# A change to a kernel

A Trainium2 kernel in raw Bass. Each change is traced through the code before it is run; then its result is given, and at the end why.

## The inputs

From the reference program:

~~~python
D_MODEL = 1024
BATCH = 1
SEQ = 512
DEPTH = 4
CTX_LEN = 256
GRID_W = 64
N_MIXERS = 3
WIDTH = D_MODEL
POOL_WINDOWS = (2, 4, 8, 16)
N_POOL_GROUPS = 4
POOL_GROUP = WIDTH // N_POOL_GROUPS
HEAD_DIM = 64
N_HEADS = WIDTH // HEAD_DIM
WIN_ROWS_MAX = 8
WIN_COLS = 16
CONV_WIDTH = 3
EPS = 1e-6
N_POOL_LAYERS = (DEPTH + 2) // 3
N_NA_LAYERS = (DEPTH + 1) // 3
N_CONV_LAYERS = DEPTH // 3
DEPTH_2 = 2
AXIS_DIM = HEAD_DIM // 2
ATTN_WIDTH = D_MODEL // 2
N_Q_HEADS = ATTN_WIDTH // HEAD_DIM
N_KV_HEADS = N_Q_HEADS // 4
KV_WIDTH = N_KV_HEADS * HEAD_DIM
FOURIER_WIDTH = D_MODEL // 4
FOURIER_GROUP = 64
N_FOURIER_GROUPS = FOURIER_WIDTH // FOURIER_GROUP
GMLP_WIDTH = D_MODEL // 4
GMLP_HEAD = 64
N_GMLP_HEADS = GMLP_WIDTH // GMLP_HEAD
CHUNK = 128
Q_BLOCK = 128
MIX_WIDTH = ATTN_WIDTH + FOURIER_WIDTH + GMLP_WIDTH
IN_WIDTH = ATTN_WIDTH + 2 * KV_WIDTH + FOURIER_WIDTH + 2 * GMLP_WIDTH
D_FF = 4 * D_MODEL
ROPE_THETA = 10000.0
_drawn_inputs = setup_inputs
def setup_inputs(seed=0):
    out = dict(first_inputs(seed))
    for name, value in second_inputs(seed + 1).items():
        if name != "x":
            out[name + "_2"] = value
    return out
def setup_inputs(seed=0):
    import zlib
    import numpy as np
    out = dict(_drawn_inputs(seed))
    spreads = {}
    factors = {'ctx': 2.821,
     'norm_g': 4.098,
     'ada_b': 3.607,
     'na_rpb': 8.0,
     'conv_db': 8.0,
     'final_g': 2.781,
     'ctx_2': 5.621,
     'norm1_g_2': 8.0,
     'norm2_g_2': 4.55,
     'q_norm_g_2': 8.0,
     'k_norm_g_2': 8.0,
     'gmlp_v_g_2': 8.0,
     'b_spatial_2': 8.0}
    for name, (base, spread) in spreads.items():
        noise = np.random.default_rng([zlib.crc32(name.encode()), seed]).standard_normal(out[name].shape)
        drawn = base * np.exp(spread * noise) if base else spread * noise
        out[name] = __import__('jax').numpy.asarray(drawn.astype(out[name].dtype))
    for name, factor in factors.items():
        out[name] = (out[name] * factor).astype(out[name].dtype)
    return out
~~~

## The kernel

This version passes the check below. Parts that the changes do not touch are left out, as marked.

~~~python
from contextlib import ExitStack
import numpy as np
from concourse import mybir
P = 128
D = 1024
KT = D // P
TX, TC = 512, 256
TT = TX + TC
NT = TT // P
EPS = 1e-6
F32 = mybir.dt.float32
F32R = mybir.dt.float32r
# ... lines 13 to 15 left out
GRID_W, ROWS, WIN = 64, 8, 16
NDR = 2 * 8 - 1
NDC = 2 * WIN - 1
NHEADS_NA = 16
PADL = 8
UX, UC = 0, TX + 2 * PADL
UW = TX + TC + 4 * PADL
# ... lines 23 to 26 left out
NA_BIAS_W = 5 * P
N_SECT = 24
DMA_SCRATCH = 2048
GELU_C = 0.7978845608028654
GELU_A = 0.044715
SECT0 = [0, 3, 6, 9, 12, 18]
ON_DVE = 6
CTX_SECT = {0, 1, 2, 3, 4} | set(range(12, 18)) | {18, 19}
class Step:
    def __init__(self, kind, T=None, m=None, src=None, ev=None, part=None, pair=None, grp=None, layer=None, sect=None,
                 nxT=0, k=None, g=None, c=None, x0=None, what=None, half=None, qt=None, st=None, eb=None, nk=None,
                 first=False, na=False, col=None, tile=None, q0=None, n0=None, nn=None, in_end=None, has_turn=False, late=False,
                 after=()):
        self.kind, self.T, self.m, self.src, self.ev, self.part, self.pair = kind, T, m, src, ev, part, pair
        self.grp, self.layer, self.sect, self.nxT, self.k, self.g, self.c = grp, layer, sect, nxT, k, g, c
        self.x0, self.what, self.half, self.qt, self.st, self.eb, self.nk = x0, what, half, qt, st, eb, nk
        self.first, self.na, self.col, self.tile, self.q0, self.n0, self.nn = first, na, col, tile, q0, n0, nn
        self.in_end, self.has_turn, self.after, self.late = in_end, has_turn, list(after), late
        self.turn, self.w, self.ada = None, None, []
        self.pt, self.reader, self.scores, self.trans, self.of, self.in_turn = 0, self, None, None, None, False
# ... lines 47 to 53 stand in the diff
        return None
    if s.kind in ("gtrans", "four1") or (s.kind == "unit" and s.ev in ACT_ONLY):
        return "act"
    return "dve"
def plan():
    steps = []
    ada_queue = [(s, k) for s in range(N_SECT) for k in range(KT)]
    results = []
    def add(kind, **a):
        s = Step(kind, **a)
        s.i = len(steps)
        steps.append(s)
        return s
    owed = [0]
    def with_ada(s, n=1):
        owed[0] += n
        for _ in range(min(2, owed[0]) if n else 0):
            if ada_queue:
                s.ada.append(ada_queue.pop(0))
                owed[0] -= 1
                if s.ada[-1] == (SECT0[4] - 1, KT - 1):
                    s.swap = True
                    break
    def half_unit(src, ev, T, part, m=0, **a):
        return add("unit" if part else "upart", src=src, ev=ev, T=T, m=m, part=part, has_turn=True, **a)
    def full(src, ev, T, m=0, after=(), chunks=1, **a):
        s = add("unit", src=src, ev=ev, T=T, m=m, part=None, has_turn=True, **a)
        s.after = list(after)
        if ev == "xupd" and m == KT - 1:
# ... lines 83 to 88 stand in the diff
        add("sq0", k=k, T=TT, x0=0)
# ... lines 90 to 100 stand in the diff
            add("cond_rows", k=0).after = [red]
        back = add("back", T=T)
        if g == 0:
            add("gain", g=g, T=T, sect=sect)
# ... lines 105 to 120 stand in the diff
                add("sq0", k=m, T=TC, x0=TX)
        y = []
        for half in range(2):
            for mm in range(4):
                m = half * 4 + mm
# ... lines 126 to 142 stand in the diff
        sc[n] = add("scores", na=True, pair=n // 8, half=n % 8 // 4, qt=n % 4, st=0, eb=n % 2, n0=n, nk=len(NA_CHUNKS[n % 4]))
        sc[n].after = [q, k]
    def na_trans(n):
        tr[n] = add("trans", na=True, eb=n % 2, col=n % 2 * P, nk=len(NA_CHUNKS[n % 4]), qt=n % 4)
# ... lines 147 to 149 left out
        soft[n] = add("soft", na=True)
        soft[n].scores, soft[n].trans = sc.get(n + 1), tr.get(n)
# ... lines 152 to 156 left out
        mm.after = [soft[n + 1], vt]
# ... lines 158 to 165 left out
    vt.after = [made["v"]]
    for n in range(n_steps):
# ... lines 168 to 170 left out
        if n + 1 < n_steps:
            src = cur if i == 7 else made
# ... lines 173 to 185 left out
        if i == 0 and t:
            vt = add("vtrans")
            vt.after = [made["v"]]
        if i == 7:
# ... lines 190 to 210 stand in the diff
        back.reader.back = back
    for L in range(2):
# ... lines 213 to 219 stand in the diff
            hn = add("hnorm", T=t, what=kind, m=m, layer=L, st=0)
            hn.after = [u]
            back = add("back", T=t)
            if kind == "sgv":
# ... lines 224 to 228 left out
        units = [("sk", 0, TT)] + [("sq", m, T) for m in range(4)] + [("v", 0, TT)]
        units += [("sf", 0, T), ("sf", 1, T), ("su", 0, T), ("su", 1, T), ("sgv", 0, T), ("sgv", 1, T)]
        hn_of = {}
        for j, (e, m, t) in enumerate(units):
# ... lines 233 to 241 stand in the diff
                if todo is not None:
                    hn_of[todo.what, todo.m] = head_steps(todo)
                if e == "sf" and m == 0:
                    vt = add("vtrans")
# ... lines 246 to 256 left out
        def four1():
            if four:
                m, n0 = four.pop(0)
# ... lines 260 to 262 left out
        hn.after = [last_in]
# ... lines 264 to 271 left out
        back = add("back", T=T)
        four1()
        back.reader = hn_of["sgv", 1] = add("gnorm", T=T, m=1, layer=L)
        back.reader.back = back
# ... lines 276 to 293 left out
        sc, tr, pv_of, soft = {}, {}, {}, {}
# ... lines 295 to 334 left out
            if values is not None:
                s_pv_out(values, tr[n])
        for n in (len(todo) - 2, len(todo) - 1) if both else (len(todo) - 4, len(todo) - 2):
            mm = s_pv(n)
# ... lines 339 to 353 stand in the diff
    for s in steps:
        if s.kind == "upart":
            s.turn, s.w = turn, w
        elif s.kind == "unit":
            if s.ev == "poolmix":
# ... lines 359 to 364 stand in the diff
            s.turn = turn
            turn += 1
        elif s.has_turn:
            s.turn = turn
            turn += 1
        elif s.idle:
            s.idle = turn
        elif s.in_turn:
            s.turn = turn
        elif s.of is not None:
# ... lines 375 to 381 stand in the diff
    a = d = 0
    for s in steps:
        s.a0, s.d0 = a, d
        a += ends_in(s) == "act"
        d += ends_in(s) == "dve"
        s.a1, s.d1 = a, d
    return steps, w, results
def build_blocks(nc, A, out):
    steps, n_units, results = plan()
    with ExitStack() as ctx:
        at = [DMA_SCRATCH + 128]
# ... lines 393 to 398 left out
        Xx = sb("x_lat", [P, KT, TX])
        xc_at = at[0]
        Xc = sb("x_ctx", [P, KT, TC])
        BIAS = [sb(f"bias{n}", [P, NA_BIAS_W], F32, xc_at + n * NA_BIAS_W * 4) for n in range(3)]
# ... lines 403 to 409 left out
        T = []
# ... lines 411 to 414 left out
        T1, T2, T3, T4 = T
        IDN, ONES, BONES, PERM = (sb(n, [P, P]) for n in ("ident", "ones", "head_ones", "rope_swap"))
        CS = sb("dft64", [P, 2 * P])
        MOD = sb("modulation", [P, N_SECT, 2, KT])
# ... lines 419 to 425 left out
        GA = sb("gain_cols", [P, 2, KT])
        ST = sb("softmax_stats", [P, 2, 8])
        EPSC, SQT = sb("eps", [P, 1]), sb("sqrt_tmp", [P, 1])
        RMS = sb("rms", [P, 2 * NT])
# ... lines 430 to 456 left out
        EX = [T4, T2]
# ... lines 458 to 461 left out
        PS = ctx.enter_context(nc.psum_tensor("turns", [P, 2, 1024], F32))
        SP_ = ctx.enter_context(nc.psum_tensor("scores", [P, 2, 1024], F32))
        def sem(name):
            return ctx.enter_context(nc.semaphore(name))
        raw_landed = [sem(f"raw_landed{n}") for n in range(2)]
        w_rounded, w_split = sem("w_rounded"), sem("w_split")
        ada_landed = [sem(f"ada_landed{n}") for n in range(2)]
        ada_done = sem("ada_done")
        crow_in, crow_tanh, crow_made = sem("cond_rows_in"), sem("cond_rows_tanh"), sem("cond_rows_made")
        cond_in = sem("cond_in")
        adx_in = [sem(f"ada_first_in{n}") for n in range(2 * KT)]
        turn_mm = sem("turn_mm")
        score_mm = [sem(f"score_mm{n}") for n in range(2)]
        act_done, dve_done = sem("act_done"), sem("dve_done")
        for_dve, for_act = sem("piece_for_dve"), sem("piece_for_act")
        act_own, dve_own = sem("act_own"), sem("dve_own")
# ... lines 478 to 483 stand in the diff
            if s.kind == "unit":
                turn_of_w[s.w] = s.turn
        step_of_turn = {s.turn: s for s in steps if s.has_turn and s.kind != "upart"}
# ... lines 487 to 492 stand in the diff
        first_ctx2 = [s for s in by_kind["sq0"] if s.x0 == TX][0]
        na_norm_end = [s for s in by_kind["ntile"] if s.g == 1][-1]
        four_first = [s for s in by_kind["four1"] if s.m == 0 and s.n0 == 0]
        sk_steps = [s for s in by_kind["unit"] if s.ev == "sk"]
        def segs(t):
            return [(0, TX)] if t == TX else [(0, TX), (TX, TC)]
# ... lines 499 to 503 left out
            return ap.rearrange("p (r b c) -> p b r c", b=4, r=ROWS, c=WIN)[:, q0 // P:q0 // P + 2]
        def paired(ap):
            return ap.rearrange("p (b r c) -> p b r c", b=2, r=ROWS, c=WIN)
# ... lines 507 to 514 stand in the diff
            sp.dma_start(CV[:], A["cond"]).then_inc(cond_in, 16)
            sp.dma_start(Xx[:], A["xT"].rearrange("(k p) t -> p k t", p=P)).then_inc(x_in, 16)
            sp.dma_start(Xc[:], A["ctxT"].rearrange("(k p) t -> p k t", p=P)).then_inc(x_in, 16)
            for dst, src in ((ONES, "ones"), (IDN, "ident"), (BONES, "bones"), (PERM, "perm"), (CS, "dft64"), (ADAB, "adab"),
                             (NG, "normg"), (PSC, "psc"), (CW, "cw"), (HG, "hg"), (EDGE, "edge")):
                sp.dma_start(dst[:], A[src]).then_inc(consts_in, 16)
            for n in range(2 * KT):
                sp.dma_start(ADX[n], A["adapack"][n % 2 * KT + n // 2]).then_inc(adx_in[n], 16)
            for c in range(2):
                sp.dma_start(CROW[:, c, :], A["crow"][c:c + 1, :].broadcast_to((P, D))).then_inc(crow_in, 16)
            for w in range(4):
                if w >= 2:
                    sp.wait_ge(w_split, w - 1)
                sp.dma_start(RAW[:, w % 2, :], A["wpack"][w]).then_inc(raw_landed[w % 2], 16)
            chunk = 2 * KT
            for s in steps:
                for _ in s.ada:
                    if chunk >= 2 * KT + 2:
                        sp.wait_ge(ada_done, chunk - 1 - 2 * KT)
                    sp.dma_start(ADR[:, chunk % 2, :], A["adapack"][chunk]).then_inc(ada_landed[chunk % 2], 16)
                    chunk += 1
                if s.swap:
                    sp.wait_ge(ada_done, chunk - 2 * KT)
                    for c in range(2):
                        sp.dma_start(CROW[:, c, :], A["crow"][2 + c:3 + c, :].broadcast_to((P, D))).then_inc(crow_in, 16)
                if s.kind == "unit" and turn_of_w[s.w] == s.turn and s.w + 4 < n_units:
                    w = s.w + 4
                    sp.wait_ge(w_split, w - 1)
                    sp.dma_start(RAW[:, w % 2, :], A["wpack"][w]).then_inc(raw_landed[w % 2], 16)
                if s is na_norm_end:
                    sp.wait_ge(dve_done, s.d1)
                    for n in range(2):
                        sp.dma_start(BIAS[n][:], A["bias"][n]).then_inc(bias_in[n], 16)
                if s.kind == "scores" and s.na and s.n0 + 2 < len(na_scores):
                    n = s.n0 + 2
                    if n >= 3:
                        sp.wait_ge(dve_done, na_scores[n - 3].reader.d1)
                    sp.dma_start(BIAS[n % 3][:], A["bias"][n]).then_inc(bias_in[n % 3], 16)
                if s is first_ctx2:
                    sp.wait_ge(dve_done, na_pv_end.d1)
# ... lines 555 to 561 stand in the diff
                    sp.dma_start(BS[:], A["bsp"][L]).then_inc(sp_in, 16)
                if s in four_first:
                    sp.wait_ge(turn_mm, s.in_end.turn + 1)
                    sp.dma_start(DC[:], A["dft_cos"]).then_inc(dft_in, 16)
                    sp.dma_start(DS[:], A["dft_sin"]).then_inc(dft_in, 16)
            for m, s in enumerate(results):
                sp.wait_ge(dve_done, s.d1)
                sp.dma_start(out[m * P:m * P + P, :], Xx[:, m, :]).then_inc(out_done, 16)
            sp.wait_ge(out_done, 16 * KT)
        @block.gpsimd
        def _(pool):
            for s in steps:
                if s in n_scaled:
                    x = s.scores
                    pool.wait_ge(dve_done, s.d1)
# ... lines 577 to 581 left out
        def _(pe):
            def wait_steps(after):
                a = max([x.a1 for x in after if ends_in(x) == "act"], default=0)
                d = max([x.d1 for x in after if ends_in(x) == "dve"], default=0)
                if a:
                    pe.wait_ge(act_done, a)
                if d:
                    pe.wait_ge(dve_done, d)
            def free_turn(s):
                if s.turn >= 2:
                    wait_steps([step_of_turn[s.turn - 2].reader])
            last_scores = [None, None]
            def free_scores(b, s):
                if last_scores[b] is not None:
                    wait_steps([last_scores[b].reader])
                last_scores[b] = s
            def keep_warm(n, turn=None):
                if turn is not None:
                    wait_steps([step_of_turn[turn - 2].reader])
                    dst = PS[:, turn % 2, 0:256]
                else:
                    if last_scores[1] is not None:
                        wait_steps([last_scores[1].reader])
                    dst = SP_[:, 1, 0:256]
# ... lines 606 to 631 stand in the diff
                    keep_warm(3)
                for x in (s, v) if v else (s,):
                    if x.part != 1:
                        pe.wait_ge(w_split, x.w + 1)
# ... lines 636 to 638 left out
                ks = list(range(KT))
                if s.part is not None:
                    ks = ks[s.part * 4:s.part * 4 + 4]
                if s.ev == "poolmix":
                    ks = [0, 1]
                if s.late:
                    ks = ks[4:] + ks[:4]
                lag = 2 if v else 0
                for j in range(len(ks) + lag):
                    if j < len(ks):
                        tile(s, ks[j], j == 0, j == len(ks) - 1)
                    if v and j >= lag:
# ... lines 651 to 656 stand in the diff
                    pe.wait_ge(consts_in, 16 * 11)
                    pe.wait_ge(dve_done, 1)
                    free_turn(s)
# ... lines 660 to 667 left out
                    ins.then_inc(turn_mm, 1)
                elif s.kind == "adared":
                    free_turn(s)
                    wait_steps(s.after)
                    for c in range(1 + (s.sect in CTX_SECT)):
                        for j in range(KT):
                            ins = pe.matmul(PS[:, b, c * KT + j:c * KT + j + 1], ACCS[c][:, j * P:j * P + P], ONES[:, 0:1],
# ... lines 675 to 694 stand in the diff
                    wait_steps(s.after)
                    free_scores(0, s)
                    for n in range(s.T // P):
                        ins = pe.matmul(SP_[:, 0, 2 * n:2 * n + 2], T2[:, n * P:n * P + P], BONES[:, 0:P:64], start=True, stop=True)
                    ins.then_inc(score_mm[0], 1)
                elif s.kind == "rope":
                    free_scores(1, s)
                    pe.matmul(SP_[:, 1, 0:TX], PERM[:], T1[:, 0:TX], start=True, stop=True).then_inc(score_mm[1], 1)
                elif s.kind == "vtrans":
# ... lines 704 to 707 left out
                    ins.then_inc(score_mm[1], 1)
                elif s.kind == "scores":
# ... lines 710 to 713 left out
                    if s.both:
# ... lines 715 to 718 left out
                        ins.then_inc(score_mm[s.st], 1)
# ... lines 720 to 724 left out
                    for n, (x, y) in enumerate(((qh, kh), (qh, kl), (ql, kh))):
                        if s.na:
                            _, at_l, at_c = score_at(s.qt)
# ... lines 728 to 734 left out
                elif s.kind == "trans":
                    if s.na:
                        wait_steps(s.after)
                        free_scores(1, s)
                        dst = SP_[:, 1, :]
                    else:
# ... lines 741 to 743 left out
                        dst = PS[:, b, :]
# ... lines 745 to 812 left out
        def _(act):
            given, taken, own = [0], [0], [0]
            def give(ins):
                given[0] += 1
                ins.then_inc(for_dve, 1)
            def take():
                taken[0] += 1
                act.wait_ge(for_act, taken[0])
            def chain(ins):
                own[0] += 1
                ins.then_inc(act_own, 1)
                act.wait_ge(act_own, own[0])
            def done(ins):
                ins.then_inc(act_done, 1)
            def load_table(f):
                chain(act.activation(SQT[:], EPSC[:], f))
            def scores_in(b, s):
                act.wait_ge(score_mm[b], s.fill)
            def round_unit(w):
                if w < n_units:
                    act.wait_ge(raw_landed[w % 2], 16 * (w // 2 + 1))
                    if w >= 3:
                        act.wait_ge(turn_mm, turn_of_w[w - 3] + 1)
                    act.activation(Wh[:, w % 3, :], RAW[:, w % 2, :], ACT.Copy).then_inc(w_rounded, 1)
            prev = None
            for s in steps + [None]:
# ... lines 839 to 843 left out
                if prev is not None and prev.kind == "ntile" and prev.g == 0 and prev.k == KT - 1:
                    round_unit(2)
                if prev is not None and (prev.kind == "cond_rows" or prev.swap):
                    n = 2 if prev.swap else 1
                    act.wait_ge(crow_in, 32 * n)
                    if prev.swap:
                        act.wait_ge(ada_done, KT * (SECT0[4] - 2))
                    else:
                        act.wait_ge(turn_mm, prev.after[0].turn + 1)
                    for c in range(2):
                        if c:
                            act.wait_ge(crow_made, 2 * n - 1)
                        act.activation(ACC[:], CROW[:, c, :], ACT.Tanh, scale=0.5).then_inc(crow_tanh, 1)
# ... lines 857 to 867 stand in the diff
                    act.wait_ge(act_done, s.a0)
# ... lines 869 to 875 stand in the diff
                    give(act.activation(CVT[:], CV[:], ACT.Tanh, scale=0.5))
                elif s.kind == "sq0":
                    if s.k == 0 and s.x0 == 0:
                        act.wait_ge(x_in, 32)
# ... lines 880 to 893 stand in the diff
                elif s.kind == "final":
                    take()
                    give(act.activation((T1, T2)[s.k % 2][:, 0:t], Xx[:, s.k, :], ACT.Square))
# ... lines 897 to 902 left out
                elif s.kind == "rope":
# ... lines 904 to 906 left out
                    if s.what == "sk":
                        dst = SKh[:, 0:t]
                    else:
                        dst = SQh[:, s.m, 0:t]
# ... lines 911 to 914 left out
                elif s.kind == "soft":
                    x = s.trans
                    if x is not None:
                        if s.na:
                            scores_in(1, x)
                            src = SP_[:, 1, 0:x.nk * P]
                        else:
                            act.wait_ge(turn_mm, x.turn + 1)
                            src = PS[:, x.turn % 2, 0:x.nk * P * (1 + x.both)]
# ... lines 924 to 927 left out
                    if x is not None:
                        st, ex, nk = ST[:, x.eb, :], EX[x.eb], x.nk * P
# ... lines 930 to 934 left out
                        else:
                            for j in range(1 + x.both):
                                part = slice(j * nk, j * nk + nk)
# ... lines 938 to 959 left out
                else:
# ... lines 961 to 970 left out
                    elif s.ev in ("gate", "cgate"):
                        give(act.activation(T1[:, 0:t], ps[:, 0:t], ACT.Tanh, scale=0.5))
                        if s.ev == "cgate":
                            take()
                            give(act.activation(Oh[:, m, :], T2[:, 0:t], ACT.Copy))
# ... lines 976 to 986 stand in the diff
                            act.activation(dst[:, TX:TT], ps[:, TX:TT], ACT.Copy)
                            give(act.activation(by_cols(dst[:, 0:TX]), by_rows(ps[:, 0:TX]), ACT.Copy))
                        else:
# ... lines 990 to 1012 left out
        def _(dve):
            taken, own = [0], [0]
            chunk = [0]
            def give(ins):
                ins.then_inc(for_act, 1)
            def take():
                taken[0] += 1
                dve.wait_ge(for_dve, taken[0])
            def chain(ins):
                own[0] += 1
                ins.then_inc(dve_own, 1)
                dve.wait_ge(dve_own, own[0])
            def done(ins):
                ins.then_inc(dve_done, 1)
            def scores_in(b, s):
                dve.wait_ge(score_mm[b], s.fill)
            def tt(dst, x, y, op):
                return dve.tensor_tensor(dst, x, y, op)
            def stt(dst, x, c, y, op0, op1):
                return dve.scalar_tensor_tensor(out=dst, in0=x, scalar=c, in1=y, op0=op0, op1=op1)
            def ada_chunk(sect, k):
# ... lines 1034 to 1037 left out
                both = sect in CTX_SECT
# ... lines 1039 to 1044 left out
            def cond_rows(n):
                for c in range(2):
                    dve.wait_ge(crow_tanh, 2 * n - 1 + c)
                    stt(CROW[:, c, :], ACC[:], 1.0, CROW[:, c, :], ALU.add, ALU.mult).then_inc(crow_made, 1)
# ... lines 1049 to 1057 stand in the diff
                        ins = dve.tensor_copy(T4[:, lo:lo + sz], sq[:, lo:lo + sz])
                    else:
                        ins = tt(T4[:, lo:lo + sz], T4[:, lo:lo + sz], sq[:, lo:lo + sz], ALU.add)
                return ins
            def window_means(s):
                w = WINDOWS[s.m // 2]
                chain(tt(T1[:, 1:UW], U[:, 0:UW - 1], U[:, 1:UW], ALU.add))
                cur, lo, hi, width = T1, 1, UW, 2
                while width < w:
                    d = width // 2
                    nxt = T2 if cur is T1 else T1
                    lo, hi = lo + d, hi - d
                    chain(tt(nxt[:, lo:hi], cur[:, lo - d:hi - d], cur[:, lo + d:hi + d], ALU.add))
                    cur, width = nxt, width * 2
                parts = [(PADL, 0, TX)] + ([(UC + PADL, TX, TC)] if s.T == TT else [])
# ... lines 1073 to 1094 left out
            for s in steps:
                b = None if s.turn is None else s.turn % 2
                ps = None if b is None else PS[:, b, :]
# ... lines 1098 to 1148 left out
                        split_unit(1)
                elif s.kind == "sq0":
                    take()
# ... lines 1152 to 1161 stand in the diff
                        normed(s, 0)
                    if s.k < KT - 1:
# ... lines 1164 to 1170 stand in the diff
                elif s.kind == "final":
                    if s.k == 0:
                        scores_in(0, s.back)
                    for k in ([0, 1] if s.k == 0 else [s.k + 1] if s.k < KT - 1 else []):
# ... lines 1175 to 1190 left out
                elif s.kind == "rope":
# ... lines 1192 to 1204 left out
                    hi, lo = (SKh[:, 0:t], SKl[:, 0:t]) if s.what == "sk" else (SQh[:, s.m, 0:t], SQl[:, s.m, 0:t])
# ... lines 1206 to 1210 left out
                elif s.kind == "soft":
                    x = s.scores
                    if x is not None:
                        st, ex, nk = ST[:, x.eb, :], EX[x.eb], x.nk * P
                        scores_in(x.st, x)
                        if s.na:
                            dve.wait_ge(bias_in[x.n0 % 3], 16 * (x.n0 // 3 + 1))
                            s0 = score_at(x.qt)[0]
                            bias = BIAS[x.n0 % 3][:, 0:nk]
# ... lines 1220 to 1272 left out
                elif s.kind == "unit":
# ... lines 1274 to 1284 left out
                        take()
                        done(rest(Ol[:, m, :], T2[:, 0:t], Oh[:, m, :]))
                    elif s.ev == "poolmix":
                        give(stt(T2[:, 0:t], ps[:, 0:t], PSC[:, s.layer, m:m + 1], G[:, m, 0:t], ALU.mult, ALU.mult))
# ... lines 1289 to 1300 stand in the diff
                        hi, lo = (Qh, Ql) if s.ev == "q" else (Kh, Kl)
                        p = s.pair % 2
                        if s.ev == "k":
                            rest(lo[:, p, TX:TT], ps[:, TX:TT], hi[:, p, TX:TT])
# ... lines 1305 to 1330 left out
                if s.kind == "ntile" and s.g == 0 and s.k == KT - 1:
# ... lines 1332 to 1365 left out
    tok = np.arange(TX)
# ... lines 1367 to 1376 left out
    at = np.full((4, ROWS, WIN, NA_BIAS_W), NDR * NDC + 1)
# ... lines 1378 to 1414 left out
        for part in (0, 1, 3, 2):
# ... lines 1416 to 1420 left out
        for part in (1, 2, 0, 3):
# ... lines 1422 to 1425 left out
    for L in range(2):
# ... lines 1427 to 1447 left out
    bias = [i["ada_b"][L][s * D:s * D + D] for L in range(4) for s in range(3)]
# ... lines 1449 to 1475 left out
~~~

## The check

Each version is built for the chip and then run in the instruction-level simulator with its race detector on. The run must end, and the outputs must be finite and agree with the reference within bounds. A version can fail by a data race, a semaphore race, a deadlock, NaN or inf, wrong values, a read of memory that it has not written, or a refusal by the build. The simulator fills memory that was never written with NaN and refuses most reads of bytes that still belong to an earlier tile.

## Change 1, to the kernel above

~~~diff
--- before.py
+++ after.py
@@ -47,7 +47,15 @@
         self.partner, self.joined, self.back, self.fill = None, False, None, 0
         self.idle = 0
         self.swap = False
+        self.tok, self.twin, self.split, self.inline, self.inside = None, None, None, False, {}
         self.both = False
+def parts_of(s):
+    if s.tok is not None:
+        return [(int(s.tok[0] >= TX), *s.tok)]
+    return [(0, 0, TX)] if s.T == TX else [(0, 0, TX), (1, TX, TC)]
+HALVES = {TX: ((0, TC), (TC, TC)), TT: ((0, TX), (TX, TC))}
+def scale_at(lo):
+    return TX if lo == TC else lo
 ACT_ONLY, DVE_ONLY = {"u", "v", "cg", "sk", "sq", "sf"}, {"cv", "cb"}
 def ends_in(s):
     if s.kind in ("upart", "scores", "trans", "pvmm", "back", "cond_rows"):
@@ -83,6 +91,8 @@
             owed[0] += 1
             chunks = 0
         with_ada(s, chunks)
+        if ev == "xupd" and a["nxT"]:
+            add("xsum", T=T, m=m)
         return s
     add("silu_c")
     for k in range(KT):
@@ -90,11 +100,60 @@
     first = add("adafirst")
     add("adape", sect=0, has_turn=True)
     del ada_queue[:2 * KT]
+    def updated_norm(src, T, after, sect_u, g, sect, late=False):
+        for m in range(KT - 3):
+            full(src, "xupd", T, m, after=after if m == 0 else (), sect=sect_u, nxT=T, late=late and m == 0)
+        at = {}
+        def part(m, tok):
+            at[m, tok] = s = add("unit", src=src, ev="xupd", T=T, m=m, sect=sect_u, nxT=T, has_turn=True)
+            s.tok, s.twin = tok, at.get((m, a))
+            if tok is a:
+                s.twin = None
+                if m < KT - 1:
+                    with_ada(s)
+                else:
+                    owed[0] += 1
+            at[m, tok, "sum"] = x = add("xsum", T=T, m=m)
+            x.tok = tok
+        def stat(tok):
+            s = add("nstat", T=T, g=g, sect=sect)
+            s.tok, s.after = tok, [at[KT - 1, tok, "sum"]]
+            return s
+        def spread(tok, st):
+            s = add("back", T=T)
+            s.tok, s.after = tok, [st]
+            return s
+        def tiles_of(tok, back, ks):
+            for k in ks:
+                tiles[tok].append(add("ntile", T=T, k=k, g=g, sect=sect))
+                tiles[tok][-1].tok, tiles[tok][-1].back = tok, back
+            back.reader = tiles[tok][-1]
+        a, b = HALVES[T]
+        tiles = {a: [], b: []}
+        part(KT - 3, a)
+        part(KT - 2, a)
+        part(KT - 1, a)
+        assert not ada_queue or ada_queue[0][0] > sect + 1
+        add("gain", g=g, T=T, sect=sect)
+        part(KT - 3, b)
+        st = stat(a)
+        part(KT - 2, b)
+        back = spread(a, st)
+        tiles_of(a, back, range(2))
+        part(KT - 1, b)
+        tiles_of(a, back, range(2, 4))
+        st_b = stat(b)
+        tiles_of(a, back, range(4, 6))
+        back_b = spread(b, st_b)
+        tiles_of(a, back, range(6, KT))
+        tiles_of(b, back_b, range(KT))
+        st_b.inline = back_b.inline = True
+        return (a, tiles[a]), (b, tiles[b]), {3: [st_b], 6: [back_b]}
     def norm(T, g, sect):
         if g:
             assert not ada_queue or ada_queue[0][0] > sect + 1
             add("gain", g=g, T=T, sect=sect)
-        add("nstat", T=T, g=g, sect=sect, has_turn=True)
+        add("nstat", T=T, g=g, sect=sect)
         if g == 0:
             red = add("adared", sect=1, has_turn=True)
             red.after = [first]
@@ -105,16 +164,17 @@
         tiles = [add("ntile", T=T, k=k, g=g, sect=sect) for k in range(KT)]
         back.reader, tiles[0].back = tiles[-1], back
         return tiles
-    def join(u, v):
+    def join(u, v, split=None):
         u.partner, v.joined = v, True
-    def pool_layer(L, T, nxT):
-        tiles = norm(T, L, SECT0[L])
+        if split is not None:
+            u.split, u.inside = split[0:2], split[2]
+    def pool_layer(L, T, tiles, split):
         d = []
         us = []
         for m in range(KT):
             us.append(full("H", "u", T, m, after=tiles if m < 2 else ()))
             d.append(add("pool", T=T, m=m))
-        join(us[0], us[1])
+        join(us[0], us[1], split)
         for m in range(KT):
             full("H", "gate", T, m, chunks=2 if L == 0 and m < 4 else 1)
             if L == 3:
@@ -126,17 +186,16 @@
                 s = add("unit", src="D", ev="poolmix", T=T, m=m, part=None, grp=mm, layer=L // 3, has_turn=True)
                 s.after = d[-1:]
                 y.append(s)
-        for m in range(KT):
-            full("H", "xupd", T, m, after=y if m == 0 else (), sect=SECT0[L] + 2, nxT=nxT)
-    pool_layer(0, TT, TT)
-    tiles = norm(TT, 1, SECT0[1])
+        return y
+    y = pool_layer(0, TT, norm(TT, 0, SECT0[0]), None)
+    split = updated_norm("H", TT, y, SECT0[0] + 2, 1, SECT0[1])
     seq = ["q", "k", "g", "v"]
     made = {}
     def first_of_pair(j, e):
-        made[e] = full("H", e, TT if e in "kv" else TX, 0, after=tiles if j < 2 else (), pair=0)
+        made[e] = full("H", e, TT if e in "kv" else TX, 0, pair=0)
     for j, e in enumerate(seq[:3]):
         first_of_pair(j, e)
-    join(made["q"], made["k"])
+    join(made["q"], made["k"], split)
     n_steps = KT * 8
     sc, tr, pv, soft = {}, {}, {}, {}
     def na_scores(n, q, k):
@@ -190,21 +249,20 @@
             made = cur or made
     na_pv_out(n_steps - 2, na_pv(n_steps - 2))
     tile_of = [pv[8 * t + 6] for t in range(KT)]
-    for m in range(KT):
-        full("O", "xupd", TX, m, after=tile_of if m == 0 else (), sect=SECT0[1] + 2, nxT=TX)
-    tiles = norm(TX, 2, SECT0[2])
+    split = updated_norm("O", TX, tile_of, SECT0[1] + 2, 2, SECT0[2])
     y = []
     for m in range(KT):
         for j, e in enumerate(["cg", "cv", "cb", "cgate"]):
-            u = full("H", e, TX, m, after=tiles if m == 0 and j < 2 else ())
+            u = full("H", e, TX, m)
             if m == 0 and j == 1:
-                join(before, u)
+                join(before, u, split)
             before = u
         y.append(u)
+    split = updated_norm("O", TX, y, SECT0[2] + 2, 3, SECT0[3])
+    y = pool_layer(3, TX, (), split)
     for m in range(KT):
-        full("O", "xupd", TX, m, after=y if m == 0 else (), sect=SECT0[2] + 2, nxT=TX)
-    pool_layer(3, TX, TX)
-    add("nstat", T=TX, g=None, sect=None, has_turn=True)
+        full("H", "xupd", TX, m, after=y if m == 0 else (), sect=SECT0[3] + 2, nxT=TX)
+    add("nstat", T=TX, g=None, sect=None)
     back = add("back", T=TX)
     for k in range(KT):
         back.reader = add("final", k=k, T=TX)
@@ -213,7 +271,9 @@
         both = L == 0
         T = TT if both else TX
         sect = SECT0[4 + L]
-        tiles = norm(TT, 4 + L, sect)
+        tiles = norm(TT, 4, sect) if both else ()
+        split = None if both else split
+        first_tile = tiles[0] if both else split[0][1][0]
         todo, rp = None, None
         def head_steps(u):
             kind, m, t = u.what, u.m, u.T
@@ -233,9 +293,10 @@
             if j < 2:
                 u = full("H", e, t, m, after=tiles, layer=L, what=e)
                 if j:
-                    join(sk, u)
+                    join(sk, u, split)
                 else:
                     sk = u
+                    sk.first_tile = first_tile
                     hn_of["sk", 0] = head_steps(u)
             else:
                 first = half_unit("H", e, t, 0, m=m)
@@ -339,15 +400,16 @@
             mm.has_turn = True
             s_pv_out(n, mm)
         ready = [pv_of[0], pv_of[1], pv_of[2], pv_of[3], mix[0], mix[1], gsp[0], gsp[1]]
-        for m in range(KT):
-            full("H", "xupd", T, m, after=ready if m == 0 else (), sect=sect + 2, nxT=T, late=m == 0)
-        tiles = norm(T, 6 + L, sect + 3)
+        split = updated_norm("H", T, ready, sect + 2, 6 + L, sect + 3, late=True)
         for c in range(4):
-            hid = [full("H", "mlp", T, m, after=tiles if c == 0 and m < 2 else ()) for m in range(KT)]
+            hid = [full("H", "mlp", T, m) for m in range(KT)]
             if c == 0:
-                join(hid[0], hid[1])
+                join(hid[0], hid[1], split)
+            if c == 3 and L == 0:
+                split = updated_norm("M", T, hid, sect + 5, 5, SECT0[5])
+                continue
             for m in range(KT):
-                s = full("M", "xupd", T, m, after=hid if m == 0 else (), sect=sect + 5, nxT=T if c == 3 and L == 0 else 0)
+                s = full("M", "xupd", T, m, after=hid if m == 0 else (), sect=sect + 5, nxT=0)
                 if c == 3 and L == 1:
                     results.append(s)
     turn, w = 0, 0
@@ -359,6 +421,8 @@
                 s.w = w
                 if s.grp == 3:
                     w += 1
+            elif s.twin is not None:
+                s.w = s.twin.w
             else:
                 s.w = w
                 w += 1
@@ -375,7 +439,7 @@
             s.turn = s.of.turn
     fills = [0, 0]
     for s in steps:
-        n = {"hnorm": 0, "back": 0, "rope": 1, "vtrans": 1, "scores": s.st, "trans": 1 if s.na else None}.get(s.kind)
+        n = {"hnorm": 0, "back": 0, "nstat": 1, "rope": 1, "vtrans": 1, "scores": s.st, "trans": 1 if s.na else None}.get(s.kind)
         if n is not None:
             fills[n] += 1
             s.fill = fills[n]
@@ -478,6 +542,7 @@
         consts_in, x_in = sem("consts_in"), sem("x_in")
         bias_in = [sem(f"bias_in{n}") for n in range(3)]
         ex_scaled = sem("probabilities_scaled")
+        tile_scaled = sem("tile_scaled")
         ctx2_in, dft_in, sp_in, out_done = sem("ctx2_in"), sem("dft_in"), sem("sp_in"), sem("out_done")
         turn_of_w = {}
         for s in steps:
@@ -487,6 +552,7 @@
         by_kind = {}
         for s in steps:
             by_kind.setdefault(s.kind, []).append(s)
+        nth_tile = {s: n + 1 for n, s in enumerate(by_kind["ntile"])}
         na_scores = [s for s in by_kind["scores"] if s.na]
         n_scaled = {s: n + 1 for n, s in enumerate(s for s in by_kind["soft"] if not s.na and s.scores is not None)}
         na_pv_end = [s for s in by_kind["pv"] if s.na][-1]
@@ -507,8 +573,8 @@
         def score_at(qt):
             local = (len(NA_CHUNKS[qt]) - 2) * P
             return (TX - local, TX - local, TX) if qt < 2 else (TX - TC, TX, TX - TC)
-        def xseg(lo, m):
-            return Xx[:, m, :] if lo == 0 else Xc[:, m, :]
+        def xseg(lo, m, sz):
+            return Xx[:, m, lo:lo + sz] if lo < TX else Xc[:, m, lo - TX:lo - TX + sz]
         block = ctx.enter_context(nc.Block())
         @block.sync
         def _(sp):
@@ -555,7 +621,7 @@
                     sp.dma_start(Xc[:], A["ctxT_2"].rearrange("(k p) t -> p k t", p=P)).then_inc(ctx2_in, 16)
                 if s in sk_steps:
                     L = sk_steps.index(s)
-                    sp.wait_ge(dve_done, s.after[0].d1)
+                    sp.wait_ge(dve_done, s.first_tile.d1)
                     sp.dma_start(ROPC[:], A["rope_cos"]).then_inc(sp_in, 16)
                     sp.dma_start(ROPS[:], A["rope_sin"]).then_inc(sp_in, 16)
                     sp.dma_start(WS[:], A["wsp"][L]).then_inc(sp_in, 16)
@@ -606,26 +672,61 @@
                 for _ in range(n):
                     pe.matmul(dst, ONES[:], CS[:], start=True, stop=True)
             src_of = {"H": (Hh, Hl), "O": (Oh, Ol), "M": (Mh, Ml), "D": (Dh, Dl)}
-            def three_pass(dst, wh, wl, xh, xl, t, first, last):
+            def three_pass(dst, wh, wl, xh, xl, parts, first, last):
                 for n, (w, x) in enumerate(((wh, xh), (wh, xl), (wl, xh))):
-                    for lo, sz in segs(t):
+                    for _, lo, sz in parts:
                         ins = pe.matmul(dst[:, lo:lo + sz], w, x[:, lo:lo + sz], start=first and n == 0,
                                         stop=last and n == 2)
                 return ins
-            def tile(s, k, first, last):
+            def tile(s, k, first, last, parts=None, final=1):
                 if len(s.after) == KT:
                     wait_steps(s.after[k:k + 1])
                 xh, xl = src_of[s.src]
                 col = (s.grp * 2 + k if s.ev == "poolmix" else k) * P
                 x = s.m // 2 * 2 + k if s.ev == "poolmix" else k
                 ins = three_pass(PS[:, s.turn % 2, :], Wh[:, s.w % 3, col:col + P], Wl[:, s.w % 3, col:col + P],
-                                 xh[:, x, :], xl[:, x, :], s.T, first and s.part != 1, last and s.part != 0)
-                if last and s.part != 0:
-                    ins.then_inc(turn_mm, 1)
+                                 xh[:, x, :], xl[:, x, :], parts or parts_of(s), first and s.part != 1, last and s.part != 0)
+                if last and final and s.part != 0:
+                    ins.then_inc(turn_mm, final)
+            def stat_sums(s):
+                for n in range(s.T // P) if s.tok is None else range(s.tok[0] // P, sum(s.tok) // P):
+                    ins = pe.matmul(SP_[:, 1, n:n + 1], T4[:, n * P:n * P + P], ONES[:, 0:1], start=True, stop=True)
+                ins.then_inc(score_mm[1], 1)
+            def scale_back(s):
+                for n in range(s.T // P) if s.tok is None else range(s.tok[0] // P, sum(s.tok) // P):
+                    c = n * P if s.tok is None else scale_at(s.tok[0]) + n * P - s.tok[0]
+                    ins = pe.transpose(SP_[:, 0, c:c + P], T3[:, n * P:n * P + P], IDN[:])
+                ins.then_inc(score_mm[0], 1)
+            def pair_by_parts(u, v):
+                for tok, tiles in u.split:
+                    both = [x for x in (u, v) if tok[0] < x.T]
+                    lag = 2 * (len(both) - 1)
+                    for j in range(KT + lag):
+                        if tok[0] == 0:
+                            for x in u.inside.get(j, ()):
+                                wait_steps(x.after)
+                                if x.kind == "nstat":
+                                    free_scores(1, x)
+                                    stat_sums(x)
+                                else:
+                                    last_scores[0] = x
+                                    scale_back(x)
+                        for x, k in zip(both, (j, j - lag)):
+                            if tok[0] == 0 and k == 0:
+                                pe.wait_ge(w_split, x.w + 1)
+                                free_turn(x)
+                            if 0 <= k < KT:
+                                if x is both[0]:
+                                    wait_steps(tiles[k:k + 1])
+                                ends = 0 if x is v and v.T < u.T else 1 + (v.T < u.T)
+                                tile(x, k, k == 0, k == KT - 1, [(None, *tok)], ends if sum(tok) == x.T else 0)
             def unit(s):
                 if s.joined:
                     return
                 v = s.partner
+                if s.split:
+                    pair_by_parts(s, v)
+                    return
                 if v:
                     keep_warm(8)
                 if s.ev == "poolmix" and s.T == TX:
@@ -651,6 +752,8 @@
                         tile(v, j - lag, j == lag, j == len(ks) + lag - 1)
             for s in steps:
                 b = None if s.turn is None else s.turn % 2
+                if s.inline:
+                    continue
                 if s.kind in ("unit", "upart"):
                     unit(s)
                 elif s.kind == "adape":
@@ -675,20 +778,22 @@
                                             start=True, stop=True)
                     ins.then_inc(turn_mm, 1)
                 elif s.kind == "nstat":
-                    if s.g != 0:
+                    if s.tok is None and s.g != 0:
                         keep_warm(26 if s.g == 4 else 8)
-                    pe.wait_ge(dve_done, s.d0)
-                    free_turn(s)
-                    for n in range(s.T // P):
-                        ins = pe.matmul(PS[:, b, n:n + 1], T4[:, n * P:n * P + P], ONES[:, 0:1], start=True, stop=True)
-                    ins.then_inc(turn_mm, 1)
+                    if s.tok is None:
+                        pe.wait_ge(dve_done, s.d0)
+                    else:
+                        wait_steps(s.after)
+                    free_scores(1, s)
+                    stat_sums(s)
                 elif s.kind == "back":
-                    keep_warm(2)
-                    pe.wait_ge(dve_done, s.d0)
+                    if s.tok is None:
+                        keep_warm(2)
+                        pe.wait_ge(dve_done, s.d0)
+                    else:
+                        wait_steps(s.after)
                     free_scores(0, s)
-                    for n in range(s.T // P):
-                        ins = pe.transpose(SP_[:, 0, n * P:n * P + P], T3[:, n * P:n * P + P], IDN[:])
-                    ins.then_inc(score_mm[0], 1)
+                    scale_back(s)
                 elif s.kind == "hnorm":
                     if s.what == "sgv" and s.m:
                         keep_warm(6)
@@ -857,11 +962,12 @@
                 prev = s
                 if s is None or s.kind in ("cond_rows", "upart", "adared", "pool", "spgate", "adape", "scores", "trans", "pvmm", "back", "gnorm", "gain", "adafirst"):
                     continue
-                if s.kind == "unit" and (s.ev in DVE_ONLY or (s.ev == "xupd" and not s.nxT)):
+                if s.kind == "unit" and (s.ev in DVE_ONLY or s.ev == "xupd"):
                     continue
-                if KT - 1 in (s.k if s.kind == "sq0" and s.x0 == 0 else None, s.m if s.kind == "unit" and s.ev == "xupd" else None):
+                if KT - 1 in (s.k if s.kind == "sq0" and s.x0 == 0 else None,
+                              s.m if s.kind == "xsum" and parts_of(s)[0][1] == 0 else None):
                     load_table(ACT.Sqrt)
-                by_piece = s.kind == "soft" and not s.na and s.trans is not None
+                by_piece = s.kind == "ntile" or s.kind == "soft" and not s.na and s.trans is not None
                 if s.d0 and not by_piece:
                     act.wait_ge(dve_done, s.d0)
                 if s.a0 and not by_piece:
@@ -869,7 +975,7 @@
                 b = None if s.turn is None else s.turn % 2
                 ps = None if b is None else PS[:, b, :]
                 t = s.T
-                if s.turn is not None and not (s.kind == "unit" and s.ev == "xupd"):
+                if s.turn is not None:
                     act.wait_ge(turn_mm, s.turn + 1)
                 if s.kind == "silu_c":
                     act.wait_ge(cond_in, 16)
@@ -880,14 +986,20 @@
                     if s.k == 0 and s.x0 == TX:
                         act.wait_ge(ctx2_in, 16)
                     for lo, sz in ([(TX, TC)] if s.x0 else segs(TT)):
-                        ins = act.activation(T1[:, lo:lo + sz], xseg(lo, s.k), ACT.Square)
+                        ins = act.activation(T1[:, lo:lo + sz], xseg(lo, s.k, sz), ACT.Square)
                     give(ins)
                 elif s.kind == "nstat":
-                    give(act.activation(RMS[:, 0:t // P], ps[:, 0:t // P], ACT.Sqrt, bias=EPSC[:], scale=1.0 / D))
+                    scores_in(1, s)
+                    n0, n1 = parts_of(s)[0][1] // P, sum(parts_of(s)[-1][1:]) // P
+                    give(act.activation(RMS[:, n0:n1], SP_[:, 1, n0:n1], ACT.Sqrt, bias=EPSC[:], scale=1.0 / D))
+                elif s.kind == "xsum":
+                    for _, lo, sz in parts_of(s):
+                        ins = act.activation(T1[:, lo:lo + sz], xseg(lo, s.m, sz), ACT.Square)
+                    give(ins)
                 elif s.kind == "ntile":
-                    take()
+                    act.wait_ge(tile_scaled, nth_tile[s])
                     src = (T1, T2)[s.k % 2]
-                    for c, (lo, sz) in enumerate(segs(t)):
+                    for c, lo, sz in parts_of(s):
                         ins = act.activation(Hh[:, s.k, lo:lo + sz], src[:, lo:lo + sz], ACT.Identity,
                                              bias=MOD[:, s.sect, c, s.k:s.k + 1], scale=1.0)
                     give(ins)
@@ -976,11 +1088,6 @@
                     elif s.ev == "poolmix":
                         take()
                         give(act.activation(Hh[:, m, 0:t], T2[:, 0:t], ACT.Copy))
-                    elif s.ev == "xupd":
-                        take()
-                        for lo, sz in segs(s.nxT):
-                            ins = act.activation(T1[:, lo:lo + sz], xseg(lo, m), ACT.Square)
-                        give(ins)
                     elif s.ev in ("q", "k"):
                         dst = (Qh if s.ev == "q" else Kh)[:, s.pair % 2]
                         if s.ev == "k":
@@ -1049,9 +1156,10 @@
                 dve.wait_ge(crow_made, 2 * n)
             def normed(s, k):
                 dst = (T1, T2)[k % 2]
-                for c, (lo, sz) in enumerate(segs(s.T)):
-                    ins = stt(dst[:, lo:lo + sz], xseg(lo, k), GA[:, c, k:k + 1], SP_[:, 0, lo:lo + sz], ALU.mult, ALU.mult)
-                give(ins)
+                for c, lo, sz in parts_of(s):
+                    at = scale_at(lo)
+                    ins = stt(dst[:, lo:lo + sz], xseg(lo, k, sz), GA[:, c, k:k + 1], SP_[:, 0, at:at + sz], ALU.mult, ALU.mult)
+                ins.then_inc(tile_scaled, 1)
             def sum_squares(k, parts, sq=T1):
                 for lo, sz in parts:
                     if k == 0:
@@ -1152,10 +1260,14 @@
                     done(sum_squares(s.k, [(TX, TC)] if s.x0 else segs(TT)))
                 elif s.kind == "nstat":
                     take()
-                    n = t // P
-                    chain(dve.reciprocal(RMS[:, 0:n], RMS[:, 0:n]))
-                    done(dve.tensor_copy(T3[:, 0:t].rearrange("p (n f) -> p n f", f=P),
-                                         RMS[:, 0:n].unsqueeze(2).broadcast_to((P, n, P))))
+                    lo, hi = parts_of(s)[0][1], sum(parts_of(s)[-1][1:])
+                    n0, n1 = lo // P, hi // P
+                    chain(dve.reciprocal(RMS[:, n0:n1], RMS[:, n0:n1]))
+                    done(dve.tensor_copy(T3[:, lo:hi].rearrange("p (n f) -> p n f", f=P),
+                                         RMS[:, n0:n1].unsqueeze(2).broadcast_to((P, n1 - n0, P))))
+                elif s.kind == "xsum":
+                    take()
+                    done(sum_squares(s.m, [x[1:] for x in parts_of(s)]))
                 elif s.kind == "ntile":
                     if s.k == 0:
                         scores_in(0, s.back)
@@ -1164,7 +1276,7 @@
                         normed(s, s.k + 1)
                     take()
                     src = (T1, T2)[s.k % 2]
-                    for c, (lo, sz) in enumerate(segs(t)):
+                    for c, lo, sz in parts_of(s):
                         ins = stt(Hl[:, s.k, lo:lo + sz], src[:, lo:lo + sz], MOD[:, s.sect, c, s.k:s.k + 1],
                                   Hh[:, s.k, lo:lo + sz].bitcast(F32), ALU.add, ALU.subtract)
                     done(ins)
@@ -1289,12 +1401,8 @@
                         take()
                         done(rest(Hl[:, m, 0:t], T2[:, 0:t], Hh[:, m, 0:t]))
                     elif s.ev == "xupd":
-                        for c, (lo, sz) in enumerate(segs(t)):
-                            ins = stt(xseg(lo, m), ps[:, lo:lo + sz], MOD[:, s.sect, c, m:m + 1], xseg(lo, m), ALU.mult, ALU.add)
-                        if s.nxT:
-                            give(ins)
-                            take()
-                            ins = sum_squares(m, segs(s.nxT))
+                        for c, lo, sz in parts_of(s):
+                            ins = stt(xseg(lo, m, sz), ps[:, lo:lo + sz], MOD[:, s.sect, c, m:m + 1], xseg(lo, m, sz), ALU.mult, ALU.add)
                         done(ins)
                     elif s.ev in ("q", "k"):
                         take()
~~~

### Trace

1. The diff, in order:
- `Step` gains `tok, twin, split, inline, inside`. `parts_of`, `HALVES` and `scale_at` are new.
- `full` adds an `xsum` step after an xupd with `nxT`.
- `updated_norm` runs the last three xupds per token half and interleaves the norm with them. `nstat` loses its turn.
- `join` carries `split`. The callers pool, NA, conv, `sk` and mlp follow.
- Twins share `w`. `nstat` fills `score_mm[1]`, in `SP_[:,1]`.
- New semaphore `tile_scaled`. `xseg` takes a size. The ROPC DMA waits on `first_tile`.
- PE: `stat_sums`, `scale_back`, `pair_by_parts`, `inline`.
- ACT: `xsum`, with `ntile` now under `by_piece`. DVE: `normed`, `nstat`, `xsum`, xupd.

2. Halves. With T=768, a=(0,512) and b=(512,256); with T=512, a=(0,256) and b=(256,256). Step order is 5a, 6a, 7a, gain, 5b, stat a, 6b, back a, tiles 0-1a, 7b, tiles 2-3a, stat b, tiles 4-5a, back b, tiles 6-7a, tiles 0-7b. Each xupd part is followed by its `xsum`. `s.twin` is the a part only for b, because `if tok is a: s.twin = None`.

3. Weights. Let units 5, 6, 7 be W-3, W-2, W-1 and the next pair W, W+1. `turn_of_w[s.w] = s.turn` keeps the b turn. Does a slot get overwritten between twins? `round_unit(W)` waits `turn_of_w[W-3]+1`, which is 5b, so no. SP sends W+1 at 5b, after `w_split` >= W; unit W-1 was split much earlier. At 6b it sends W+2 after W is split, and at 7b W+3 after W+1. No cycle appears. The lines that call `round_unit` and the split inside the ACT and DVE loops are left out; poolmix already shares a `w` over several units, and SP's printed guard is `turn_of_w[s.w] == s.turn`.

4. Is the stat path of half a ordered? PE waits for xsum 7a, then writes `SP_[:,1,0:4]`. ACT waits for `d0` (through xsum 5b, whose matmuls PE issued earlier) and `score_mm[1]`. DVE takes, inverts, chains and writes `T3[:,0:512]`. `back` waits for `nstat`. The 6b work between them touches `T4[512:768]`, which PE does not read for a.

5. Could the inline stat deadlock? At j=2 PE has waited for tile 2a. At j=3 it waits for xsum 7b, which DVE runs before tile 2a. It then writes columns 4,5 of `SP_[:,1]`, after `free_scores(1, x)` has waited for stat a's reader. ACT blocks at stat b after tile 3a, and PE reaches j=3 without tile 4a. At j=6 `back_b` waits for stat b, which precedes tile 4a on DVE. The fill numbers match, since no other `score_mm` increment lies between. This closes.

6. `last_scores[0] = x` has no wait. Does `back_b` write a bank DVE is reading? Half a uses columns 0-511 (or 0-255) and half b starts at `scale_at` = 512 in both cases. A bank holds 512 fp32, so b lies in the second bank. That bank's older readers were waited for by `free_scores(0, s)` at back a. The Trainium skill puts collisions per bank and quadrant, so different banks are safe. No conflict.

7. `ntile` on ACT drops the `dve_done` and `act_done` waits. `normed` increments `tile_scaled` once per tile: tile 0 does k=0 and k=1, tile 1 does k=2, tile 7 does none. That is eight per half in `nth_tile` order, from DVE alone. T1/T2 reuse: `normed(k+1)` follows DVE's `take()` for tile k-1, so ACT has finished that read. DVE's read of `src` comes after a take that follows `tile_scaled`, so the same-engine read is ordered too.

8. Does xsum 7b disturb T1 under the tiles of a? It writes `T1[lo:lo+sz]` for b only. ACT waits `d0` first, so xsum 6b's read is over. T4's sum-to-sum dependence on DVE goes through the same `d0` wait and the take. `Hh` columns of a are written only after `back` a, hence after every xupd matmul on a; 6b and 7b read b columns through `parts_of(s)`.

9. for_act: `take()` left ntile and xupd on ACT, and the matching `give` left `normed` and xupd on DVE. for_dve: each `xsum`, `nstat` and `ntile` gives once and takes once, in step order. Balanced.

10. Pair accumulation. For T=512 both halves of `u` share a PSUM bank. Half a closes at k=7 of its pass before half b's `start=True`. The Trainium skill says that such a start clears bits over the bank, not data, so finished a sums remain. `u` and `v` have different turns, hence different banks. Two interleaved open groups never share a bank.

11. `turn_mm`. Equal T: +1 each at the end of half b, u at j=7 and v at j=9. q (512) with k (768): q gets 1 in half a, and k gets 1 in half b, where `both=[v]`. sk (768) with sq (512): `v` gets 0 and `u` gets 2 at the end of b, after v's last matmul. Is an increment of 2 legal? The overview speaks of compute increments of 1; `then_inc` takes an amount, and no printed line refuses 2. The waits are `>=`, and both turns are complete at that instant. A small build risk remains.

12. `free_turn(v)` waits for turn v-2 = 7b's DVE step, which needs nothing from the pair. `free_turn(u)` waits for 6b. Fine.

13. ROPC/WS DMAs now follow tile 0a, while 7b still reads M. The addresses are left out, so could they alias M? On SP the sk unit first runs `sp.wait_ge(w_split, w - 1)`, which needs unit sk.w+2 split, whose rounding waited for `turn_of_w[sk.w-1]`, that is 7b. So 7b's matmuls have ended before those DMAs. Closed for M.

14. BIAS over x_ctx: `na_norm_end` is the last g=1 tile, now 7b's tile, after the final `normed` read of Xc. Closed.

15. Full xupds: `a["nxT"]` is always passed. `xsum` with no `tok` covers all columns, and ACT reads X after `dve_done`. `load_table(ACT.Sqrt)` fires at xsum 7a. The gain stays before stat a; the ada count matches the old one (seven with chunks, the last owed).

16. `nstat` without `tok` now writes `SP_[:,1]`. `keep_warm` in `back` writes there too, but waits for `last_scores[1].reader`, which is nstat's DVE end. `final` keeps its own path: xsum, then nstat with g None.

17. Weighing. No certain fault was found. The riskiest new access is the waitless `back_b` write into `SP_[:,0]`, closed by `return TX if lo == TC else lo`, which puts it in the other bank. What remains is the unseen rounding guard and the increment of 2. Forecast: the version should pass.

Verdict before the run: it passes the check (chance of passing: 84 in 100).

### Result

The version passed the check. It also gave the right result on a Trainium2 chip.

## Why change 1 passed

A near version failed with a data race:

~~~text
PsumBankConflict: PSUM bank conflict (core 0): Activation READ(turns) and the earlier PE WRITE(turns) both use PSUM bank 3, partitions 0-31, and nothing orders them: the earlier instruction is PE instruction #11025 and engine Activation is only synchronized with PE instructions through #11001.
Prior Instruction I-13817 :  PE Matmult out=[dt.float32@turns_set+1536:[[2048, 128], [1, 256]]] in=[dt.float32r@h_hi_54_set+5888:[[6144, 128], [1, 256]], dt.float32r@w_lo_58_set+896:[[3072, 128], [1, 128]]] start_tensor_calc=False stop_tensor_calc=True tile_size=(128, 128) tile_position=(0, 0)  update:S[turn_mm]++1
[cut]
~~~

From that version to this one:

~~~diff
--- before.py
+++ after.py
@@ -679,5 +679,5 @@
                                         stop=last and n == 2)
                 return ins
-            def tile(s, k, first, last, parts=None, final=True):
+            def tile(s, k, first, last, parts=None, final=1):
                 if len(s.after) == KT:
                     wait_steps(s.after[k:k + 1])
@@ -688,5 +688,5 @@
                                  xh[:, x, :], xl[:, x, :], parts or parts_of(s), first and s.part != 1, last and s.part != 0)
                 if last and final and s.part != 0:
-                    ins.then_inc(turn_mm, 1)
+                    ins.then_inc(turn_mm, final)
             def stat_sums(s):
                 for n in range(s.T // P) if s.tok is None else range(s.tok[0] // P, sum(s.tok) // P):
@@ -719,5 +719,6 @@
                                 if x is both[0]:
                                     wait_steps(tiles[k:k + 1])
-                                tile(x, k, k == 0, k == KT - 1, [(None, *tok)], sum(tok) == x.T)
+                                ends = 0 if x is v and v.T < u.T else 1 + (v.T < u.T)
+                                tile(x, k, k == 0, k == KT - 1, [(None, *tok)], ends if sum(tok) == x.T else 0)
             def unit(s):
                 if s.joined:
~~~

The place that could most easily break is `turn_mm` when the second unit of a pair is shorter. In the second layer of the `for L in range(2)` loop, `sk` has 768 tokens and `sq` 512, and the halves are (0,512) and (512,256). `sq` therefore ends with half a, while `sk` still has half b to write. ACT waits only for a count, `act.wait_ge(turn_mm, s.turn + 1)`, so an increment from `sq` passes for the end of `sk`.

The near version gave 1 wherever `sum(tok) == x.T`. Its message fits: the write at `turns` 1536 covers columns 512 to 767 of the odd turn, bank 3. `h_hi` offset 5888 is 7·768+512 and `w_lo` offset 896 is 7·128: k=7, half b, the last pass. ACT was synchronized through #11001, and 8·3 = 24 matmuls later stands #11025. So #11001 is likely the last `sq` matmul and the read likely that of `sk`.

Now `ends = 0 if x is v and v.T < u.T else 1 + (v.T < u.T)` gives `sq` nothing and `sk` 2 at its own end. The rule is from the code (a count names no unit) and the message; the PSUM page says that engines meeting in one bank and quadrant collide.

The trace in hindsight. The forecast was right. Step 11 decided it: it found `v` gets 0 and `u` gets 2 at the end of half b, which is the repaired line, though it did not spell out that an early count from `sq` would release the reader of `sk`. Step 17 ranked the waitless `back_b` write as riskiest; the near version's run broke at step 11's place instead. The result settles step 11's doubt: the increment of 2 builds, and it ran right on the chip, although the overview page speaks of compute increments of 1. Step 3 rested on left-out calls of `round_unit` and the split, and step 13 on left-out addresses, which it closed through 7b's matmuls.

To carry over. When two units that share one counting semaphore are interleaved in parts, check that their increments come in the order of the counts waited for, above all where the later unit is shorter and finishes first.
